# A change to a kernel

A Trainium2 kernel in Tile for eight cores. Each change is traced through the code before it is run; then its result is given, and at the end why.

## The inputs

From the reference program:

~~~python
D_MODEL = 1024
BATCH = 1
SEQ = 512
DEPTH = 1
CHUNK = 64
N_MIXERS = 2
N_GDN_LAYERS = (DEPTH + N_MIXERS - 1) // N_MIXERS
N_SB_LAYERS = DEPTH // N_MIXERS
GDN_HEAD_DIM = 128
GDN_QK_HEADS = D_MODEL // GDN_HEAD_DIM
GDN_V_HEADS = 2 * GDN_QK_HEADS
GDN_KEY_DIM = GDN_QK_HEADS * GDN_HEAD_DIM
GDN_VAL_DIM = GDN_V_HEADS * GDN_HEAD_DIM
GDN_CONV_DIM = 2 * GDN_KEY_DIM + GDN_VAL_DIM
GDN_IN_DIM = GDN_CONV_DIM + GDN_VAL_DIM + 2 * GDN_V_HEADS
CONV_WIDTH = 4
SB_HEAD_DIM = 64
SB_HEADS = D_MODEL // SB_HEAD_DIM
Q_BLOCK = 128
FFN_HIDDEN = -(-(8 * D_MODEL) // (3 * 256)) * 256
EPS = 1e-6
kernel_name = "hybrid_gdn_stickbreaking_trunk"
_drawn_inputs = setup_float32
def setup_float32(seed: int = 0) -> dict:
    key = jax.random.key(0)
    ks = jax.random.split(key, 20)
    nrm = jax.random.normal
    f32 = jnp.float32
    x = nrm(ks[0], (BATCH, SEQ, D_MODEL), f32)
    gdn_w_in = nrm(ks[1], (N_GDN_LAYERS, D_MODEL, GDN_IN_DIM), f32) * D_MODEL ** -0.5
    gdn_conv_w = nrm(ks[2], (N_GDN_LAYERS, GDN_CONV_DIM, CONV_WIDTH), f32) * CONV_WIDTH ** -0.5
    gdn_a_log = jnp.log(jax.random.uniform(ks[3], (N_GDN_LAYERS, GDN_V_HEADS), f32, 1.0, 16.0))
    dt = jnp.exp(jax.random.uniform(ks[4], (N_GDN_LAYERS, GDN_V_HEADS), f32,
                                    math.log(1e-3), math.log(1e-1)))
    gdn_dt_bias = dt + jnp.log(-jnp.expm1(-dt))
    gdn_norm_w = 1.0 + 0.02 * nrm(ks[5], (N_GDN_LAYERS, GDN_HEAD_DIM), f32)
    gdn_w_out = nrm(ks[6], (N_GDN_LAYERS, GDN_VAL_DIM, D_MODEL), f32) * GDN_VAL_DIM ** -0.5
    sb_w_qkv = nrm(ks[7], (N_SB_LAYERS, D_MODEL, 3 * D_MODEL), f32) * D_MODEL ** -0.5
    sb_w_o = nrm(ks[8], (N_SB_LAYERS, D_MODEL, D_MODEL), f32) * D_MODEL ** -0.5
    mix_norm_w = 1.0 + 0.02 * nrm(ks[9], (DEPTH, D_MODEL), f32)
    ffn_norm_w = 1.0 + 0.02 * nrm(ks[10], (DEPTH, D_MODEL), f32)
    ffn_w_gate = nrm(ks[11], (DEPTH, D_MODEL, FFN_HIDDEN), f32) * D_MODEL ** -0.5
    ffn_w_up = nrm(ks[12], (DEPTH, D_MODEL, FFN_HIDDEN), f32) * D_MODEL ** -0.5
    ffn_w_down = nrm(ks[13], (DEPTH, FFN_HIDDEN, D_MODEL), f32) * FFN_HIDDEN ** -0.5
    final_norm_w = 1.0 + 0.02 * nrm(ks[14], (D_MODEL,), f32)
    return {"x": x, "gdn_w_in": gdn_w_in, "gdn_conv_w": gdn_conv_w, "gdn_a_log": gdn_a_log,
            "gdn_dt_bias": gdn_dt_bias, "gdn_norm_w": gdn_norm_w, "gdn_w_out": gdn_w_out,
            "sb_w_qkv": sb_w_qkv, "sb_w_o": sb_w_o, "mix_norm_w": mix_norm_w,
            "ffn_norm_w": ffn_norm_w, "ffn_w_gate": ffn_w_gate, "ffn_w_up": ffn_w_up,
            "ffn_w_down": ffn_w_down, "final_norm_w": final_norm_w}
def setup_float32(seed=0):
    import zlib
    import numpy as np
    out = dict(_drawn_inputs(seed))
    spreads = {}
    factors = {'gdn_norm_w': 4.45, 'mix_norm_w': 2.993, 'ffn_norm_w': 4.415, 'final_norm_w': 2.871}
    for name, (base, spread) in spreads.items():
        noise = np.random.default_rng([zlib.crc32(name.encode()), seed]).standard_normal(out[name].shape)
        drawn = base * np.exp(spread * noise) if base else spread * noise
        out[name] = __import__('jax').numpy.asarray(drawn.astype(out[name].dtype))
    for name, factor in factors.items():
        out[name] = (out[name] * factor).astype(out[name].dtype)
    return out
def setup_inputs():
    return {k: jnp.asarray(v).astype(jnp.bfloat16) for k, v in setup_float32(0).items()}
~~~

## The kernel

This version passes the check below. Parts that the changes do not touch are left out, as marked.

~~~python
from concourse import mybir, masks
import concourse.bass as bass
from concourse.kernels.custom_comms import mesh
AF = mybir.ActivationFunctionType
ALU = mybir.AluOpType
BF = mybir.dt.bfloat16
F32 = mybir.dt.float32
G8 = [list(range(8))]
EPS = 1e-6
ALL = ("core_a", "core_b", "hbm")
def input_shard_spec():
    return {
        "ffn_w_gate": (None, None, ALL),
        "ffn_w_up": (None, None, ALL),
        "ffn_w_down": (None, ALL, None),
    }
def bc(ap, axis, n):
    a = ap.unsqueeze(axis)
    shp = list(a.shape)
    shp[axis] = n
    return a.broadcast_to(shp)
def kernel(tc, ins, outs):
    nc = tc.nc
    V, S, P, T = nc.vector, nc.scalar, nc.gpsimd, nc.tensor
    x = ins["x"][0]
    w_in = ins["gdn_w_in"][0].rearrange("(k p) n -> p k n", p=128)
    with tc.sbuf_pool(name="sb", bufs=1) as sb, tc.psum_pool(name="ps", bufs=8) as pp:
        def tl(shape, dt, name, tag=None):
            if tag:
                return sb.tile(shape, dt, name=name, tag=tag)
            return sb.tile(shape, dt, name=name)
        def bank(name, dt=F32, shape=None, tag="t"):
            return pp.tile(shape or [128, 512], dt, name=name, tag=tag, bufs={"t": 4, "f": 3, "s": 1}[tag])
# ... lines 34 to 36 left out
        for n in range(4):
            nc.sync.dma_start(xt[n][:], x[n * 128 : (n + 1) * 128, :])
        nc.scalar.dma_start(mxn[:], ins["mix_norm_w"][0].rearrange("(k p) -> k p", p=128))
        pid = nc.sync.partition_id()
        wk = tl([128, 8, 128], BF, "wk", "wk")
        wq = tl([128, 8, 128], BF, "wq", "wq")
        wv = tl([128, 8, 256], BF, "wv", "wv")
        wz = tl([128, 8, 256], BF, "wz", "wz")
        wba = tl([128, 8, 4], BF, "wba")
        cw = tl([128, 4, 4], BF, "cw")
        dt_b = tl([128, 2], BF, "dt_b")
        al_b = tl([128, 2], BF, "al_b")
        cv = ins["gdn_conv_w"][0]
        nc.sync.dma_start(wk[:], w_in[:, :, bass.ds(pid * 128 + 1024, 128)])
        nc.sync.dma_start(cw[:, 1, :], cv[bass.ds(pid * 128 + 1024, 128), :])
        nc.sync.dma_start(wba[:, :, 0:2], w_in[:, :, bass.ds(pid * 2 + 6144, 2)])
        nc.sync.dma_start(wba[:, :, 2:4], w_in[:, :, bass.ds(pid * 2 + 6160, 2)])
        nc.sync.dma_start(dt_b[:], ins["gdn_dt_bias"][0:1, bass.ds(pid * 2, 2)].partition_broadcast(128))
        nc.sync.dma_start(al_b[:], ins["gdn_a_log"][0:1, bass.ds(pid * 2, 2)].partition_broadcast(128))
        nc.sync.dma_start(wv[:], w_in[:, :, bass.ds(pid * 256 + 2048, 256)])
        nc.sync.dma_start(cw[:, 2:4, :], cv[bass.ds(pid * 256 + 2048, 256), :].rearrange("(v p) j -> p v j", p=128))
        nc.sync.dma_start(wq[:], w_in[:, :, bass.ds(pid * 128, 128)])
        nc.sync.dma_start(cw[:, 0, :], cv[bass.ds(pid * 128, 128), :])
        nc.sync.dma_start(wz[:], w_in[:, :, bass.ds(pid * 256 + 4096, 256)])
        nc.sync.dma_start(nrm[0:8, :], ins["ffn_norm_w"][0].rearrange("(k p) -> k p", p=128))
        nc.sync.dma_start(nrm[8:16, :], ins["final_norm_w"].rearrange("(k p) -> k p", p=128))
        nc.sync.dma_start(nrm[16:17, :], ins["gdn_norm_w"][0:1, :])
        xo = tl([64, 1024], BF, "xo")
        nc.sync.dma_start(xo[:], x[bass.ds(pid * 64, 64), :])
        wo = tl([128, 16, 1024], BF, "wo")
        for i in range(4):
            nc.sync.dma_start(wo[:, 4 * i : 4 * i + 4, :], ins["gdn_w_out"][0, 512 * i : 512 * i + 512, :].rearrange("(k p) n -> p k n", p=128))
        wg = tl([128, 8, 352], BF, "wg")
        wu = tl([128, 8, 352], BF, "wu")
        wd = tl([128, 3, 1024], BF, "wd")
        nc.sync.dma_start(wg[:], ins["ffn_w_gate"][0].rearrange("(k p) n -> p k n", p=128))
        nc.sync.dma_start(wu[:], ins["ffn_w_up"][0].rearrange("(k p) n -> p k n", p=128))
        nc.sync.dma_start(wd[:, 0:2, :], ins["ffn_w_down"][0, 0:256, :].rearrange("(k p) n -> p k n", p=128))
        nc.sync.dma_start(wd[0:96, 2, :], ins["ffn_w_down"][0, 256:352, :])
        HS = [slice(0, 64), slice(64, 128)]
        E = mybir.EngineType
        v42 = lambda t: t.rearrange("p (n h) -> p n h", h=2)
        idb = tl([128, 128], BF, "idb")
# ... lines 80 to 88 left out
        ones = tl([128, 128], BF, "ones")
# ... lines 90 to 95 left out
        pj = tl([128, 4, 515], BF, "pj")
        rb = tl([128, 512], F32, "rb")
        psm = bank("psm", tag="s")
        pba = psm[:, 0:16].rearrange("p (n c) -> p n c", c=4)
        pst = psm[:, 32:64]
        def mkdg(eng, g):
            eng.tensor_tensor(dg[:, g], bc(idb[:], 1, 4), bc(cw[:, g, :], 2, 128), ALU.mult)
        def proj(gi, w, tag="f"):
            p = bank("pproj", tag=tag)
            for k in range(8):
                T.matmul(p[:], w[:, k, :], hT[:, k, :], start=(k == 0), stop=(k == 7))
            V.tensor_tensor(pj[:, gi, 3:515], p[:], rb[:], ALU.mult)
        def dummy(n):
            for _ in range(n):
                T.matmul(pwarm[:], warm[:, 0:128], warm[:], start=True, stop=True)
        b16 = tl([128, 128], BF, "b16")
        b32 = tl([128, 128], BF, "b32")
        def blockdiag(b, n):
            nb_ = 128 // n
            P.memset(b[:], 1.0)
            v = b[:].rearrange("p (a f) -> p a f", f=n)
            P.affine_select(out=v, in_=v, compare_op=ALU.is_ge, fill=0.0, base=0, pattern=[[-n, nb_], [0, n]], channel_multiplier=1)
            P.affine_select(out=v, in_=v, compare_op=ALU.is_ge, fill=0.0, base=n - 1, pattern=[[n, nb_], [0, n]], channel_multiplier=-1)
        with tc.manual_schedule(engines={E.PE, E.Activation, E.DVE, E.Pool}):
# ... lines 120 to 140 left out
            def xtr(n):
                for k in range(8):
                    T.transpose(pt[n // 2, k // 4][:, k % 4, (n % 2) * 128 : (n % 2) * 128 + 128], xt[n][:, k * 128 : (k + 1) * 128], idb[:])
            def xsq(n):
                junk = sb.tile([128, 1024], BF, name="junk", bufs=1)
                S.activation(junk[:], xt[n][:], AF.Square, scale=1.0 / 32, accum_out=ssx[:, n : n + 1])
            def xr(a, b):
                P.tensor_scalar(ssx[:, a:b], ssx[:, a:b], EPS, None, ALU.add)
                P.tensor_tensor(rx[:, a:b], ssx[:, a:b], mhalf[:, a:b], ALU.pow)
            def xev(eng, hf, k):
                cs = slice(hf * 256, hf * 256 + 256)
                src = pt[hf, k // 4][:, k % 4, :]
                if eng is S:
                    S.activation(hT[:, k, cs], src, AF.Copy, scale=nw[:, 20 + k : 21 + k])
                else:
                    V.tensor_scalar(hT[:, k, cs], src, nw[:, 20 + k : 21 + k], None, ALU.mult)
            xtr(0)
            T.transpose(pnw[:, 20:28], mxn[:], idb[0:8, 0:8])
            junk0 = tl([128, 1024], BF, "junk0")
            V.scalar_tensor_tensor(junk0[:], xt[0][:], 1.0 / 1024, xt[0][:], ALU.mult, ALU.mult, accum_out=ssx[:, 0:1])
            V.tensor_copy(nw[:, 20:28], pnw[:, 20:28])
            xtr(1)
            P.tensor_tensor(Lb[:], BDb[:], Ub[:], ALU.subtract)
            P.memset(mi[:], 0.0)
            P.memset(ms[:], 0.0)
            for hs in HS:
                P.affine_select(out=ms[hs], in_=ms[hs], compare_op=ALU.is_gt, fill=-30000.0, base=0, pattern=[[-1, 64]], channel_multiplier=1)
            for k in range(8):
                xev(V, 0, k)
            xsq(1)
            xtr(2)
            xtr(3)
            xsq(2)
            for hs in HS:
                P.affine_select(out=mi[hs], in_=mi[hs], compare_op=ALU.is_ge, fill=-30000.0, base=0, pattern=[[1, 64]], channel_multiplier=-1)
            xr(0, 3)
            for k in range(4):
                xev(V, 1, k)
            xsq(3)
            xr(3, 4)
            for hs in HS:
                P.tensor_copy(L64[hs], Lb[hs, hs])
            for k in range(4, 8):
                xev(S, 1, k)
            V.tensor_copy(rxh[:], rx[:])
            V.tensor_tensor(rxl[:], rx[:], rxh[:], ALU.subtract)
            mkdg(V, 1)
            for hs in HS:
                P.tensor_copy(U64[hs], Ub[hs, hs])
            P.memset(halfb[:], 0.0)
            P.memset(halfb[0:64, 0, :], 1.0)
# ... lines 192 to 195 left out
            def kproj(hf, ks):
                cs = slice(hf * 256, hf * 256 + 256)
                for k in ks:
                    T.matmul(pk_[:, cs], wk[:, k, :], hT[:, k, cs], start=(k == 0), stop=(k == 7))
            def baproj(hf):
                for n in (2 * hf, 2 * hf + 1):
                    for k in range(8):
                        T.matmul(pba[:, n, :], hT[:, k, n * 128 : (n + 1) * 128], wba[:, k, :], start=(k == 0), stop=(k == 7))
            def rbmm(ns):
                for n in ns:
                    T.matmul(prb[:, n * 128 : (n + 1) * 128], rxh[:, n : n + 1].broadcast_to([128, 128]), idb[:], start=True, stop=False)
                    T.matmul(prb[:, n * 128 : (n + 1) * 128], rxl[:, n : n + 1].broadcast_to([128, 128]), idb[:], start=False, stop=True)
# ... lines 208 to 238 left out
            lb = tl([128, 2, 8], BF, "lb")
            V.scalar_tensor_tensor(v42(gb[:]), v42(sp[:, 0:8]), -1.0, bc(eA[:], 1, 4), ALU.mult, ALU.mult)
            gL = tl([128, 8, 64], BF, "gL")
            gU = tl([128, 8, 64], BF, "gU")
            st = tl([128, 7, 8], F32, "st")
            V.tensor_scalar(st[:, 5], sp[:, 8:16], -1.0, None, ALU.mult)
            V.tensor_scalar(lb[:, 0], sp[:, 8:16], -1.0, None, ALU.mult)
            V.tensor_tensor(lb[:, 1], st[:, 5], lb[:, 0], ALU.subtract)
            V.tensor_tensor(gL[:], bc(L64[:], 1, 8), bc(gb[:], 2, 64), ALU.mult)
            P.tensor_tensor(gU[:], bc(U64[:], 1, 8), bc(gb[:], 2, 64), ALU.mult)
            V.scalar_tensor_tensor(v42(g[:]), v42(sp[:, 0:8]), -1.0, bc(eA[:], 1, 4), ALU.mult, ALU.mult)
            V.tensor_tensor(gl[:], g[:], gb[:], ALU.subtract)
            blockdiag(b16, 16)
            blockdiag(b32, 32)
            pck = bank("pck")
            kth = tl([128, 512], F32, "kth")
            kT = tl([128, 512], BF, "kT")
            sqk = tl([128, 512], BF, "sqk")
            c0, c1 = slice(0, 256), slice(256, 512)
            bv = [bank("pv0"), None]
            def vproj(h, ks):
                for k in ks:
                    T.matmul(bv[h][:], wv[:, k, 128 * h : 128 * h + 128], hT[:, k, :], start=(k == 0), stop=(k == 7))
            for hf in range(2):
                cs = slice(hf * 256, hf * 256 + 256)
                for j in range(4):
                    T.matmul(pck[:, cs], dg[:, 1, j, :], pj[:, 1, hf * 256 + j : hf * 256 + j + 256], start=(j == 0), stop=(j == 3))
            for i in range(2):
                T.matmul(pEs[:], idb[:], bc(lb[:, i], 2, 64), start=False, stop=False)
            vproj(0, range(0, 2))
            T.matmul(pEs[:], Ub[:], gL[:], start=False, stop=True)
# ... lines 270 to 292 left out
            for n in range(4):
                for c in range(2):
                    ks = kT[:, n * 128 + c * 64 : n * 128 + c * 64 + 64]
                    T.matmul(pKK[HS[c], n, :], ks, ks, start=True, stop=True)
            for n in range(4):
                T.matmul(psk[:, n : n + 1], sqk[:, n * 128 : (n + 1) * 128], ones[:, 0:1], start=True, stop=True)
            pkr = bank("pkr", BF, [128, 4, 128])
            for n in range(4):
                T.transpose(pkr[:, n, :], kT[:, n * 128 : (n + 1) * 128], idb[:])
            bv[1] = bank("pv1", tag="f")
            vproj(1, range(0, 5))
            Esv = Es[:].rearrange("p (n h) j -> p n h j", h=2)
            V.tensor_scalar(rk2[:], psk[:], -1.0, -4 * EPS, ALU.mult, ALU.add)
            V.reciprocal(rk2[:], rk2[:])
            def mkN(i):
                for n in (2 * i, 2 * i + 1):
                    V.scalar_tensor_tensor(Ns[i][:, 2 * (n % 2) : 2 * (n % 2) + 2, :], bc(pKK[:, n, :], 1, 2), rk2[:, n : n + 1], Esv[:, n], ALU.mult, ALU.mult)
            mkN(0)
            mkN(1)
            Ei = tl([128, 4, 2, 64], BF, "Ei")
            kr = tl([128, 4, 128], BF, "kr")
            id64 = tl([128, 64], BF, "id64")
            m16 = tl([128, 64], BF, "m16")
            m32 = tl([128, 64], BF, "m32")
            m64 = tl([128, 64], BF, "m64")
            exb = tl([128, 7, 8], BF, "exb")
            nbg = tl([128, 8], BF, "nbg")
            qraw = tl([128, 512], F32, "qraw")
            vraw = [tl([128, 512], F32, f"vraw{h}") for h in range(2)]
            S.activation(vraw[0][:], bv[0][:], AF.Copy)
            S.activation(kr[:], pkr[:], AF.Copy)
            S.activation(Ei[:].rearrange("p n h j -> p (n h) j"), pEi[:], AF.Exp)
            S.activation(ex[:].rearrange("p a b -> p (a b)"), st[:].rearrange("p a b -> p (a b)"), AF.Exp)
            S.preload_act_table_set("silu_and_others")
            V.tensor_copy(exb[:].rearrange("p a b -> p (a b)"), ex[:].rearrange("p a b -> p (a b)"))
            V.tensor_tensor(v42(nbg[:]), v42(ex[:, 6]), bc(rk2[:], 2, 2), ALU.mult)
            mplus = tl([128, 4], F32, "mplus")
            P.memset(mplus[:], 0.5)
            for hs in HS:
                P.tensor_copy(m16[hs], b16[hs, hs])
                P.tensor_copy(id64[hs], idb[hs, hs])
                P.tensor_tensor(m32[hs], b32[hs, hs], b16[hs, hs], ALU.subtract)
                P.tensor_tensor(m64[hs], ones[hs, hs], b32[hs, hs], ALU.subtract)
            mkdg(P, 2)
            mkdg(P, 3)
            def mm(out, lhsT, rhs, start=True, stop=True):
                for m in range(4):
                    for c in range(2):
                        T.matmul(out[HS[c], m, :], lhsT[HS[c], m, :], rhs[HS[c], m, :], start=start, stop=(start or m == 3))
            def pb(name, dt=F32):
                return bank(name, dt, [128, 4, 64])
            D = [dict(N=Ns[i]) for i in range(2)]
            kd = tl([128, 8, 128], BF, "kd")
            kbn = tl([128, 8, 128], BF, "kbn")
            def tstep(name, f, eng, add=None):
                def run():
                    ps_ = []
                    for i in range(2):
                        p = pb("p" + name)
                        f(p, D[i])
                        ps_.append(p)
                    for i in range(2):
                        t = tl([128, 4, 64], BF, f"{name}_{i}")
                        if add == "I":
                            V.tensor_tensor(t[:], ps_[i][:], bc(id64[:], 1, 4), ALU.add)
                        elif add:
                            V.tensor_tensor(t[:], ps_[i][:], D[i][add][:], ALU.add)
                        elif eng[i] == "S":
                            S.activation(t[:], ps_[i][:], AF.Copy)
                        else:
                            V.tensor_copy(t[:], ps_[i][:])
                        D[i][name] = t
                return run
            def first():
                ps_ = []
                for i in range(2):
# ... lines 369 to 371 left out
                    for m in range(4):
                        for c in range(2):
                            T.transpose(pNT[HS[c], m, :], Ns[i][HS[c], m, :], idb[HS[c], HS[c]])
                    for nm in ("N16", "T1", "N16T", "NT", "B32T", "B64T"):
                        d[nm] = tl([128, 4, 64], BF, f"{nm}_{i}")
                    V.tensor_tensor(d["N16"][:], Ns[i][:], bc(m16[:], 1, 4), ALU.mult)
                    V.tensor_tensor(d["N16T"][:], pNT[:], bc(m16[:], 1, 4), ALU.mult)
                for i in range(2):
                    S.activation(D[i]["NT"][:], ps_[i][:], AF.Copy)
                for i in range(2):
                    d = D[i]
                    V.tensor_tensor(d["T1"][:], d["N16"][:], bc(id64[:], 1, 4), ALU.add)
                for i in range(2):
                    P.tensor_tensor(D[i]["B32T"][:], D[i]["NT"][:], bc(m32[:], 1, 4), ALU.mult)
            def pool2(h):
                P.tensor_tensor(pj[:, 2 + h, 3:515], vraw[h][:], rb[:], ALU.mult)
            def pool3():
                for i in range(2):
                    P.tensor_tensor(D[i]["B64T"][:], D[i]["NT"][:], bc(m64[:], 1, 4), ALU.mult)
                P.tensor_scalar(rk[:], rk2[:], -1.0, None, ALU.mult)
                P.tensor_tensor(rk[:], rk[:], mplus[:], ALU.pow)
            def e_q():
                S.activation(qraw[:], bq[0][:], AF.Copy)
                mkdg(P, 0)
                P.tensor_tensor(pj[:, 0, 3:515], qraw[:], rb[:], ALU.mult)
            bq = []
            def u_q(ks):
                def f():
                    if not bq:
                        bq.append(bank("pq", tag="f"))
                    for k in ks:
                        T.matmul(bq[0][:], wq[:, k, :], hT[:, k, :], start=(k == 0), stop=(k == 7))
                return f
            def e_kd(m):
                S.activation(kd[:, m, :], kr[:, m // 2, :], AF.Copy, scale=ex[:, 4, m : m + 1])
            W1 = tl([128, 8, 128], BF, "W1")
            W2 = tl([128, 8, 64], BF, "W2")
            GT = tl([128, 8, 128], BF, "GT")
            BT = tl([128, 8, 64], BF, "BT")
            def mmw(p, lhsT, rhs, i, start=True):
                for m in range(4):
                    for c in range(2):
                        T.matmul(p[HS[c], m, :], lhsT[HS[c], m, :], rhs[HS[c], 4 * i + m, :], start=start, stop=(start or m == 3))
            def w1(i):
                p = bank("pW1", F32, [128, 4, 128])
                mmw(p, D[i]["T5"], kd, i)
                S.activation(W1[:, 4 * i : 4 * i + 2, :], p[:, 0:2], AF.Copy)
                V.tensor_copy(W1[:, 4 * i + 2 : 4 * i + 4, :], p[:, 2:4])
            def w2(i):
                p = pb("pW2")
                mmw(p, D[i]["T5"], ATf, i)
                S.activation(W2[:, 4 * i : 4 * i + 4, :], p[:], AF.Copy)
            def gt(i):
                p = bank("pGT", F32, [128, 4, 128])
                T.matmul(p[:], idb[:], W1[:, 4 * i : 4 * i + 4, :], start=True, stop=False)
                mmw(p, D[i]["X2"], W1, i, start=False)
                S.activation(GT[:, 4 * i : 4 * i + 2, :], p[:, 0:2], AF.Copy)
                V.tensor_copy(GT[:, 4 * i + 2 : 4 * i + 4, :], p[:, 2:4])
            def bt(i):
                p = pb("pBT")
                mmw(p, D[i]["X2"], W2, i)
                V.tensor_tensor(BT[:, 4 * i : 4 * i + 4, :], p[:], W2[:, 4 * i : 4 * i + 4, :], ALU.add)
            crit = [
                first,
                tstep("P2", lambda p, d: mm(p, d["N16T"], d["N16"]), "VS"),
                tstep("P2T", lambda p, d: mm(p, d["N16"], d["N16T"]), "SV"),
                tstep("P4", lambda p, d: mm(p, d["P2T"], d["P2"]), "VS"),
                tstep("P4T", lambda p, d: mm(p, d["P2"], d["P2T"]), "SV"),
                tstep("T2", lambda p, d: mm(p, d["P2T"], d["T1"]), "V", "T1"),
                tstep("P8T", lambda p, d: mm(p, d["P4"], d["P4T"]), "V", "I"),
                tstep("T3", lambda p, d: mm(p, d["P4T"], d["T2"]), "V", "T2"),
                tstep("T4", lambda p, d: mm(p, d["P8T"], d["T3"]), "VS"),
                tstep("T4T", lambda p, d: mm(p, d["T3"], d["P8T"]), "SV"),
                tstep("X", lambda p, d: mm(p, d["B32T"], d["T4"]), "VS"),
                tstep("T5", lambda p, d: mm(p, d["T4T"], d["X"]), "V", "T4"),
                tstep("X2", lambda p, d: mm(p, d["B64T"], d["T5"]), "VS"),
            ]
            dE = tl([128, 8, 64], BF, "dE")
            qT = tl([128, 512], BF, "qT")
            qr = tl([128, 4, 128], BF, "qr")
            AT = tl([128, 4, 2, 64], BF, "AT")
            ATf = AT[:].rearrange("p n h j -> p (n h) j")
            sqq = tl([128, 512], BF, "sqq")
            s2 = tl([128, 4], F32, "s2")
            sq = tl([128, 4], F32, "sq")
# ... lines 457 to 460 left out
            B = {}
            def u_qconv():
                B["pcq"] = p = bank("pcq", tag="f")
                for j in range(4):
                    T.matmul(p[:], dg[:, 0, j, :], pj[:, 0, j : j + 512], start=(j == 0), stop=(j == 3))
            def e_qconv():
                S.activation(qT[:], B["pcq"][:], AF.Silu)
            def u_qk():
                B["pQK"] = p = bank("pQK", F32, [128, 4, 64], "f")
                for n in range(4):
                    for c in range(2):
                        cs = slice(n * 128 + c * 64, n * 128 + c * 64 + 64)
                        T.matmul(p[HS[c], n, :], kT[:, cs], qT[:, cs], start=True, stop=True)
                B["pqr"] = p = bank("pqr", BF, [128, 4, 128], "f")
                for n in range(4):
                    T.transpose(p[:, n, :], qT[:, n * 128 : (n + 1) * 128], idb[:])
            qk_s = tl([128, 4, 64], BF, "qk_s")
            def e_qk():
                S.activation(qk_s[:], B["pQK"][:], AF.Copy)
                S.activation(qr[:], B["pqr"][:], AF.Copy)
                P.tensor_tensor(sqq[:], qT[:], qT[:], ALU.mult)
                P.tensor_tensor(AT[:], bc(qk_s[:], 2, 2), Ei[:], ALU.mult)
            def u_psq():
                for n in range(4):
                    T.matmul(psm[:, 128 + n : 129 + n], sqq[:, n * 128 : (n + 1) * 128], ones[:, 0:1], start=True, stop=True)
            def e_psq():
                V.tensor_scalar(s2[:], psm[:, 128:132], EPS, 16384.0, ALU.add, ALU.mult)
                V.reciprocal(s2[:], s2[:])
                V.tensor_scalar(sq[:], s2[:], 128.0, None, ALU.mult)
                P.tensor_tensor(sq[:], sq[:], mplus[:], ALU.pow)
            def e_v(h):
                S.activation(vraw[h][:], bv[h][:], AF.Copy)
            def u_v1(ks):
                def f():
                    if bv[1] is None:
                        bv[1] = bank("pv1", tag="f")
                    vproj(1, ks)
                return f
            def u_vconv(half):
                def f():
                    B["pvc", half] = p = bank("pvc", F32, [128, 2, 2, 128], "f")
                    for h in range(2):
                        for n2 in range(2):
                            n = half * 2 + n2
                            for j in range(4):
                                T.matmul(p[:, n2, h, :], pj[:, 2 + h, n * 128 + j : n * 128 + j + 128], dg[:, 2 + h, j, :], start=(j == 0), stop=(j == 3))
                return f
            def e_vconv(half):
                if half == 0:
                    V.tensor_tensor(v42(vsc[:]), v42(ex[:, 5]), bc(rk[:], 2, 2), ALU.mult)
                S.activation(vh[:, half * 2 : half * 2 + 2], B["pvc", half][:], AF.Silu)
                ms_ = slice(4 * half, 4 * half + 4)
                P.tensor_tensor(vb[:, ms_], vh[:, half * 2 : half * 2 + 2].rearrange("p n h d -> p (n h) d"), bc(vsc[:, ms_], 2, 128), ALU.mult)
            def u_z(n, part):
                def f():
                    if part == 0:
                        B["pz", n] = bank("pz", F32, [128, 256], "f")
                    for k in range(4 * part, 4 * part + 4):
                        T.matmul(B["pz", n][:], hT[:, k, n * 128 : (n + 1) * 128], wz[:, k, :], start=(k == 0), stop=(k == 7))
                return f
            def e_z(n):
                S.activation(sz[:, n, :], B["pz", n][:], AF.Silu, scale=rx[:, n : n + 1])
                P.tensor_tensor(sz[:, n, :], sz[:, n, :], sq[:, n : n + 1].broadcast_to([128, 256]), ALU.mult)
            nop = lambda: None
            def u_nw():
                pnw = B["pnw"] = bank("pnw2", BF, [128, 28], "f")
                T.transpose(pnw[:, 0:17], nrm[:], idb[0:17, 0:17])
            def seq(*fs):
                def f():
                    for g_ in fs:
                        g_()
                return f
            kds = lambda *ms_: (lambda: [e_kd(m) for m in ms_])
            fill = [
                (nop, lambda: pool2(0)),
                (u_v1(range(5, 8)), lambda: e_v(1)),
                (u_q(range(0, 3)), seq(lambda: pool2(1), pool3)),
                (nop, nop),
                (u_q(range(3, 6)), kds(0, 1)),
                (u_vconv(0), lambda: e_vconv(0)),
                (u_q(range(6, 8)), seq(e_q, kds(2, 3))),
                (nop, kds(4, 5)),
                (u_vconv(1), seq(lambda: e_vconv(1), kds(6, 7))),
                (nop, nop),
                (u_qconv, e_qconv),
                (nop, nop),
                (u_qk, e_qk),
            ]
            pend = nop
            for c_, (uu, ee) in zip(crit, fill):
                c_()
                pend()
                uu()
                pend = ee
            pend()
            QT = tl([128, 2, 8, 64], BF, "QT")
            MT = tl([128, 2, 8, 128], BF, "MT")
            def op_M(i, c, eng):
                p = bank("pMT", F32, [128, 4, 128])
                for m in range(4):
                    T.matmul(p[:, m, :], kbn[HS[c], 4 * i + m, :], GT[HS[c], 4 * i + m, :], start=True, stop=True)
                o_ = MT[:, c, 4 * i : 4 * i + 4, :]
                if eng is V:
                    V.tensor_copy(o_, p[:])
                else:
                    S.activation(o_, p[:], AF.Copy)
            def op_Q(i, c):
                p = bank("pQT", F32, [128, 4, 64], "f")
                for m in range(4):
                    mm_ = 4 * i + m
                    T.matmul(p[:, m, :], qr[HS[c], mm_ // 2, :], dE[HS[c], mm_, :], start=True, stop=False)
                    T.matmul(p[:, m, :], kbn[HS[c], mm_, :], BT[HS[c], mm_, :], start=False, stop=True)
                S.activation(QT[:, c, 4 * i : 4 * i + 4, :], p[:], AF.Copy)
# ... lines 574 to 579 left out
            GV = {}
            def op_GV(ch):
                if ch > 6:
                    return
                n, c = ch // 2, ch % 2
                GV[ch] = p = bank("pGV", F32, [128, 2, 128])
                for h in range(2):
                    T.matmul(p[:, h, :], GT[HS[c], 2 * n + h, :], vb[HS[c], 2 * n + h, :], start=(h == 0), stop=(ch == 0 and h == 1))
            def chain(ch):
                n, c = ch // 2, ch % 2
                hist.append(list(Ss))
                if ch == 7:
                    return
                p = GV[ch]
                if ch > 0:
                    for h in range(2):
                        T.matmul(p[:, h, :], MT[:, c, 2 * n + h, :], Ss[h][:], start=False, stop=(h == 1))
                for h in range(2):
                    m = 2 * n + h
                    Sn = sb.tile([128, 128], BF, name=f"S{h}_{ch}")
                    if ch > 0:
                        V.scalar_tensor_tensor(Sn[:], Ss[h][:], ex[:, 2 + c, m : m + 1], p[:, h, :], ALU.mult, ALU.add)
                    else:
                        V.tensor_copy(Sn[:], p[:, h, :])
                    Ss[h] = Sn
                if ch >= 1:
                    op_GV(ch + 2)
            def outmm(n):
                B["po", n] = po = bank("po", F32, [128, 2, 128], "f" if n < 2 else "t")
                for h in range(2):
                    for c in range(2):
                        T.matmul(po[HS[c], h, :], BT[HS[c], 2 * n + h, :], vb[HS[c], 2 * n + h, :], start=(h == 0), stop=(n == 0 and c == 0 and h == 1))
                for c in range(2):
                    if n == 0 and c == 0:
                        continue
                    for h in range(2):
                        T.matmul(po[HS[c], h, :], QT[:, c, 2 * n + h, :], hist[2 * n + c][h][:], start=False, stop=(h == 1))
            def outa(n):
                po = B["po", n]
                for h in range(2):
                    m = 2 * n + h
                    jk = sb.tile([128, 128], BF, name="jk", bufs=2)
                    S.activation(jk[:], po[:, h, :], AF.Square, accum_out=oss[:, m : m + 1])
                ms2 = slice(2 * n, 2 * n + 2)
                V.tensor_scalar(orr[:, ms2], oss[:, ms2], s2[:, n : n + 1], EPS, ALU.mult, ALU.add)
                P.tensor_tensor(orr[:, ms2], orr[:, ms2], mhalf[:, 0:2], ALU.pow)
            def outb(n):
                po = B["po", n]
                for h in range(2):
                    m = 2 * n + h
                    V.scalar_tensor_tensor(og[:, m, :], po[:, h, :], orr[:, m : m + 1], sz[:, n, h * 128 : h * 128 + 128], ALU.mult, ALU.mult)
            def outc(n):
                p = bank("poT", BF, [128, 2, 128])
                for h in range(2):
                    T.transpose(p[:, h, :], og[:, 2 * n + h, :], idb[:])
                S.activation(oT[:, :, n * 128 : (n + 1) * 128], p[:], AF.Copy, scale=nw[:, 16:17])
            z = lambda n, part: u_z(n, part)()
            def dummy2(n):
                p = bank("pwarm2", tag="f")
                for _ in range(n):
                    T.matmul(p[:], warm[:, 0:128], warm[:], start=True, stop=True)
            P.tensor_tensor(kbn[:].rearrange("p (n h) d -> p n h d", h=2), bc(kr[:], 2, 2), bc(v42(nbg[:]), 3, 128), ALU.mult)
            P.tensor_tensor(dE[:], bc(id64[:], 1, 8), bc(exb[:, 0], 2, 64), ALU.mult)
            w1(0)
            w1(1)
            u_psq()
            gt(0)
            w2(0)
            z(0, 0)
            op_GV(0)
            op_GV(1)
            op_M(0, 1, V)
            op_M(0, 0, S)
            e_psq()
            z(0, 1)
            gt(1)
            u_nw()
            V.tensor_copy(nw[:, 0:17], B["pnw"][:, 0:17])
            chain(0)
            op_GV(2)
            bt(0)
            w2(1)
            e_z(0)
            chain(1)
            op_Q(0, 1)
            z(1, 0)
            chain(2)
            op_M(1, 0, S)
            z(1, 1)
            chain(3)
            op_M(1, 1, S)
            op_Q(0, 0)
            e_z(1)
            chain(4)
            bt(1)
            outmm(0)
            z(2, 0)
            outa(0)
            chain(5)
            op_Q(1, 0)
            z(2, 1)
            outmm(1)
            chain(6)
            e_z(2)
            op_Q(1, 1)
            outa(1)
            outb(0)
            chain(7)
            z(3, 0)
            outmm(2)
            outb(1)
            outmm(3)
            outa(2)
            outa(3)
            z(3, 1)
            outc(0)
            e_z(3)
            outc(1)
            outb(2)
            outb(3)
            outc(2)
            outc(3)
            dummy2(4)
            S.preload_act_table_set("sqrt_and_others")
        oA = tl([128, 8, 2, 64], BF, "oA")
        mesh.tile_mesh_alltoall_device(tc, oA[:], oT[:], "R p h (S t) -> S p R h t", replica_groups=G8)
        epsb = tl([128, 1], F32, "epsb")
        P.memset(epsb[:], EPS)
        with tc.manual_schedule(engines={E.PE, E.Activation, E.DVE}):
            pxo = bank("pxo", BF, [128, 8, 64], "f")
            for k in range(8):
                T.transpose(pxo[:, k, :], xo[:, k * 128 : (k + 1) * 128], idb[0:64, 0:64])
            xoT = tl([128, 8, 64], BF, "xoT")
            S.activation(xoT[:], pxo[:], AF.Copy)
            x1 = tl([128, 8, 64], F32, "x1")
            x2 = tl([128, 8, 64], F32, "x2")
# ... lines 716 to 722 left out
            def normmm(j):
                for c in (2 * j, 2 * j + 1):
                    T.matmul(pn[:], ones[:], sqx[:, c, :], start=(c == 0), stop=(c == 7))
# ... lines 726 to 755 left out
        with tc.manual_schedule(engines={E.PE, E.Activation, E.DVE}):
# ... lines 757 to 760 left out
            def gmm(i, w, p, ks):
                n = 128 if i < 2 else 96
                for k in ks:
                    T.matmul(p[0:n, :].rearrange("p (r t) -> p r t", t=64), w[:, k, i * 128 : i * 128 + n], h2A[k // 2][:, :, k % 2, :], start=(k == 0), stop=(k == 7))
# ... lines 765 to 768 left out
            def gate(i):
                n = 128 if i < 2 else 96
                gmm(*grp[2 * i], range(2, 8))
                tg = sb.tile([128, 512], F32, name="tg", bufs=1)
                sg_[i] = sb.tile([128, 512], BF, name="sg", bufs=1)
                sr_[i] = sb.tile([128, 512], BF, name="sr", bufs=2)
                V.tensor_tensor(tg[0:n, :], grp[2 * i][2][0:n, :], rAf[0:n, :], ALU.mult)
                S.activation(sg_[i][0:n, :], tg[0:n, :], AF.Silu)
                V.tensor_tensor(sr_[i][0:n, :], sg_[i][0:n, :], rbf[0:n, :], ALU.mult)
            def up(i):
                n = 128 if i < 2 else 96
                gmm(*grp[2 * i + 1], range(2, 8))
                V.tensor_tensor(act[0:n, i, :], grp[2 * i + 1][2][0:n, :], sr_[i][0:n, :], ALU.mult)
# ... lines 782 to 788 left out
            def down(c, is_):
                if c not in py:
                    py[c] = bank("py")
                for i in is_:
                    n = 128 if i < 2 else 96
                    T.matmul(py[c][:], wd[0:n, i, c * 128 : (c + 1) * 128], act[0:n, i, :], start=(i == 0), stop=(i == 2))
            def dev(c):
                if c % 2 == 0:
                    V.tensor_copy(yb[c // 2][:, c % 2, :], py[c][:])
                else:
                    S.activation(yb[c // 2][:, c % 2, :], py[c][:], AF.Copy)
# ... lines 800 to 818 left out
            def ysum(j):
                js = slice(2 * j, 2 * j + 2)
                p2 = bank("p2", F32, [128, 2, 64], "f")
                for r in range(8):
                    T.matmul(p2[:], idb[:], yA[j][:, r], start=(r == 0), stop=(r == 7))
                V.tensor_tensor(x2[:, js], p2[:], x1[:, js], ALU.add)
                S.activation(sqy[:, js], x2[:, js], AF.Square)
                V.tensor_tensor(y2[:, js], x2[:, js], bc(nw[:, 8 + 2 * j : 10 + 2 * j], 2, 64), ALU.mult)
            def yfin(j):
                for c in (2 * j, 2 * j + 1):
                    for a in range(2):
                        T.matmul(pnc[HS[a], :], sqy[:, c, :], ones[:, 0:1], start=(c == 0), stop=(c == 7))
                for c in (2 * j, 2 * j + 1):
                    T.transpose(pf_[(c % 4) // 2][HS[c // 4], c % 2, :], y2[:, c, :], idb[:])
# ... lines 833 to 856 left out
~~~

## The check

Each version is built for the chip and then run in the instruction-level simulator with its race detector on. The run must end, and the outputs must be finite and agree with the reference within bounds. A version can fail by a data race, a semaphore race, a deadlock, NaN or inf, wrong values, a read of memory that it has not written, or a refusal by the build. The simulator fills memory that was never written with NaN and refuses most reads of bytes that still belong to an earlier tile. Tile gives a tile its slot at its first write; tiles of one tag take their slots in the order in which the code first writes them, while other ready work may be reordered; a deadlock over slots is found when the kernel is built.

## Change 1, to the kernel above

~~~diff
--- before.py
+++ after.py
@@ -53,10 +53,10 @@
         nc.sync.dma_start(wba[:, :, 2:4], w_in[:, :, bass.ds(pid * 2 + 6160, 2)])
         nc.sync.dma_start(dt_b[:], ins["gdn_dt_bias"][0:1, bass.ds(pid * 2, 2)].partition_broadcast(128))
         nc.sync.dma_start(al_b[:], ins["gdn_a_log"][0:1, bass.ds(pid * 2, 2)].partition_broadcast(128))
+        nc.sync.dma_start(cw[:, 2:4, :], cv[bass.ds(pid * 256 + 2048, 256), :].rearrange("(v p) j -> p v j", p=128))
+        nc.sync.dma_start(cw[:, 0, :], cv[bass.ds(pid * 128, 128), :])
         nc.sync.dma_start(wv[:], w_in[:, :, bass.ds(pid * 256 + 2048, 256)])
-        nc.sync.dma_start(cw[:, 2:4, :], cv[bass.ds(pid * 256 + 2048, 256), :].rearrange("(v p) j -> p v j", p=128))
         nc.sync.dma_start(wq[:], w_in[:, :, bass.ds(pid * 128, 128)])
-        nc.sync.dma_start(cw[:, 0, :], cv[bass.ds(pid * 128, 128), :])
         nc.sync.dma_start(wz[:], w_in[:, :, bass.ds(pid * 256 + 4096, 256)])
         nc.sync.dma_start(nrm[0:8, :], ins["ffn_norm_w"][0].rearrange("(k p) -> k p", p=128))
         nc.sync.dma_start(nrm[8:16, :], ins["final_norm_w"].rearrange("(k p) -> k p", p=128))
@@ -173,6 +173,8 @@
             xsq(2)
             for hs in HS:
                 P.affine_select(out=mi[hs], in_=mi[hs], compare_op=ALU.is_ge, fill=-30000.0, base=0, pattern=[[1, 64]], channel_multiplier=-1)
+            blockdiag(b16, 16)
+            blockdiag(b32, 32)
             xr(0, 3)
             for k in range(4):
                 xev(V, 1, k)
@@ -248,8 +250,20 @@
             P.tensor_tensor(gU[:], bc(U64[:], 1, 8), bc(gb[:], 2, 64), ALU.mult)
             V.scalar_tensor_tensor(v42(g[:]), v42(sp[:, 0:8]), -1.0, bc(eA[:], 1, 4), ALU.mult, ALU.mult)
             V.tensor_tensor(gl[:], g[:], gb[:], ALU.subtract)
-            blockdiag(b16, 16)
-            blockdiag(b32, 32)
+            mkdg(P, 2)
+            mkdg(P, 3)
+            id64 = tl([128, 64], BF, "id64")
+            m16 = tl([128, 64], BF, "m16")
+            m32 = tl([128, 64], BF, "m32")
+            m64 = tl([128, 64], BF, "m64")
+            mplus = tl([128, 4], F32, "mplus")
+            P.memset(mplus[:], 0.5)
+            for hs in HS:
+                P.tensor_copy(m16[hs], b16[hs, hs])
+                P.tensor_copy(id64[hs], idb[hs, hs])
+                P.tensor_tensor(m32[hs], b32[hs, hs], b16[hs, hs], ALU.subtract)
+                P.tensor_tensor(m64[hs], ones[hs, hs], b32[hs, hs], ALU.subtract)
+            mkdg(P, 0)
             pck = bank("pck")
             kth = tl([128, 512], F32, "kth")
             kT = tl([128, 512], BF, "kT")
@@ -309,32 +323,23 @@
                     V.scalar_tensor_tensor(Ns[i][:, 2 * (n % 2) : 2 * (n % 2) + 2, :], bc(pKK[:, n, :], 1, 2), rk2[:, n : n + 1], Esv[:, n], ALU.mult, ALU.mult)
             mkN(0)
             mkN(1)
+            V.tensor_tensor(pj[:, 2, 3:515], bv[0][:], rb[:], ALU.mult)
             Ei = tl([128, 4, 2, 64], BF, "Ei")
             kr = tl([128, 4, 128], BF, "kr")
-            id64 = tl([128, 64], BF, "id64")
-            m16 = tl([128, 64], BF, "m16")
-            m32 = tl([128, 64], BF, "m32")
-            m64 = tl([128, 64], BF, "m64")
             exb = tl([128, 7, 8], BF, "exb")
             nbg = tl([128, 8], BF, "nbg")
-            qraw = tl([128, 512], F32, "qraw")
-            vraw = [tl([128, 512], F32, f"vraw{h}") for h in range(2)]
-            S.activation(vraw[0][:], bv[0][:], AF.Copy)
             S.activation(kr[:], pkr[:], AF.Copy)
             S.activation(Ei[:].rearrange("p n h j -> p (n h) j"), pEi[:], AF.Exp)
             S.activation(ex[:].rearrange("p a b -> p (a b)"), st[:].rearrange("p a b -> p (a b)"), AF.Exp)
             S.preload_act_table_set("silu_and_others")
             V.tensor_copy(exb[:].rearrange("p a b -> p (a b)"), ex[:].rearrange("p a b -> p (a b)"))
             V.tensor_tensor(v42(nbg[:]), v42(ex[:, 6]), bc(rk2[:], 2, 2), ALU.mult)
-            mplus = tl([128, 4], F32, "mplus")
-            P.memset(mplus[:], 0.5)
-            for hs in HS:
-                P.tensor_copy(m16[hs], b16[hs, hs])
-                P.tensor_copy(id64[hs], idb[hs, hs])
-                P.tensor_tensor(m32[hs], b32[hs, hs], b16[hs, hs], ALU.subtract)
-                P.tensor_tensor(m64[hs], ones[hs, hs], b32[hs, hs], ALU.subtract)
-            mkdg(P, 2)
-            mkdg(P, 3)
+            P.tensor_scalar(rk[:], rk2[:], -1.0, None, ALU.mult)
+            P.tensor_tensor(rk[:], rk[:], mplus[:], ALU.pow)
+            kbn = tl([128, 8, 128], BF, "kbn")
+            P.tensor_tensor(kbn[:].rearrange("p (n h) d -> p n h d", h=2), bc(kr[:], 2, 2), bc(v42(nbg[:]), 3, 128), ALU.mult)
+            dE = tl([128, 8, 64], BF, "dE")
+            P.tensor_tensor(dE[:], bc(id64[:], 1, 8), bc(exb[:, 0], 2, 64), ALU.mult)
             def mm(out, lhsT, rhs, start=True, stop=True):
                 for m in range(4):
                     for c in range(2):
@@ -343,7 +348,6 @@
                 return bank(name, dt, [128, 4, 64])
             D = [dict(N=Ns[i]) for i in range(2)]
             kd = tl([128, 8, 128], BF, "kd")
-            kbn = tl([128, 8, 128], BF, "kbn")
             def tstep(name, f, eng, add=None):
                 def run():
                     ps_ = []
@@ -383,17 +387,11 @@
                     V.tensor_tensor(d["T1"][:], d["N16"][:], bc(id64[:], 1, 4), ALU.add)
                 for i in range(2):
                     P.tensor_tensor(D[i]["B32T"][:], D[i]["NT"][:], bc(m32[:], 1, 4), ALU.mult)
-            def pool2(h):
-                P.tensor_tensor(pj[:, 2 + h, 3:515], vraw[h][:], rb[:], ALU.mult)
             def pool3():
                 for i in range(2):
                     P.tensor_tensor(D[i]["B64T"][:], D[i]["NT"][:], bc(m64[:], 1, 4), ALU.mult)
-                P.tensor_scalar(rk[:], rk2[:], -1.0, None, ALU.mult)
-                P.tensor_tensor(rk[:], rk[:], mplus[:], ALU.pow)
             def e_q():
-                S.activation(qraw[:], bq[0][:], AF.Copy)
-                mkdg(P, 0)
-                P.tensor_tensor(pj[:, 0, 3:515], qraw[:], rb[:], ALU.mult)
+                V.tensor_tensor(pj[:, 0, 3:515], bq[0][:], rb[:], ALU.mult)
             bq = []
             def u_q(ks):
                 def f():
@@ -446,7 +444,6 @@
                 tstep("T5", lambda p, d: mm(p, d["T4T"], d["X"]), "V", "T4"),
                 tstep("X2", lambda p, d: mm(p, d["B64T"], d["T5"]), "VS"),
             ]
-            dE = tl([128, 8, 64], BF, "dE")
             qT = tl([128, 512], BF, "qT")
             qr = tl([128, 4, 128], BF, "qr")
             AT = tl([128, 4, 2, 64], BF, "AT")
@@ -465,6 +462,7 @@
                     T.matmul(p[:], dg[:, 0, j, :], pj[:, 0, j : j + 512], start=(j == 0), stop=(j == 3))
             def e_qconv():
                 S.activation(qT[:], B["pcq"][:], AF.Silu)
+                P.tensor_tensor(sqq[:], qT[:], qT[:], ALU.mult)
             def u_qk():
                 B["pQK"] = p = bank("pQK", F32, [128, 4, 64], "f")
                 for n in range(4):
@@ -478,8 +476,7 @@
             def e_qk():
                 S.activation(qk_s[:], B["pQK"][:], AF.Copy)
                 S.activation(qr[:], B["pqr"][:], AF.Copy)
-                P.tensor_tensor(sqq[:], qT[:], qT[:], ALU.mult)
-                P.tensor_tensor(AT[:], bc(qk_s[:], 2, 2), Ei[:], ALU.mult)
+                V.tensor_tensor(AT[:], bc(qk_s[:], 2, 2), Ei[:], ALU.mult)
             def u_psq():
                 for n in range(4):
                     T.matmul(psm[:, 128 + n : 129 + n], sqq[:, n * 128 : (n + 1) * 128], ones[:, 0:1], start=True, stop=True)
@@ -488,8 +485,8 @@
                 V.reciprocal(s2[:], s2[:])
                 V.tensor_scalar(sq[:], s2[:], 128.0, None, ALU.mult)
                 P.tensor_tensor(sq[:], sq[:], mplus[:], ALU.pow)
-            def e_v(h):
-                S.activation(vraw[h][:], bv[h][:], AF.Copy)
+            def e_v1():
+                V.tensor_tensor(pj[:, 3, 3:515], bv[1][:], rb[:], ALU.mult)
             def u_v1(ks):
                 def f():
                     if bv[1] is None:
@@ -519,7 +516,11 @@
                         T.matmul(B["pz", n][:], hT[:, k, n * 128 : (n + 1) * 128], wz[:, k, :], start=(k == 0), stop=(k == 7))
                 return f
             def e_z(n):
+                e_za(n)
+                e_zb(n)
+            def e_za(n):
                 S.activation(sz[:, n, :], B["pz", n][:], AF.Silu, scale=rx[:, n : n + 1])
+            def e_zb(n):
                 P.tensor_tensor(sz[:, n, :], sz[:, n, :], sq[:, n : n + 1].broadcast_to([128, 256]), ALU.mult)
             nop = lambda: None
             def u_nw():
@@ -532,19 +533,19 @@
                 return f
             kds = lambda *ms_: (lambda: [e_kd(m) for m in ms_])
             fill = [
-                (nop, lambda: pool2(0)),
-                (u_v1(range(5, 8)), lambda: e_v(1)),
-                (u_q(range(0, 3)), seq(lambda: pool2(1), pool3)),
+                (u_v1(range(5, 8)), nop),
+                (u_q(range(0, 3)), e_v1),
+                (u_q(range(3, 6)), pool3),
+                (u_q(range(6, 8)), nop),
+                (u_vconv(0), seq(e_q, kds(0, 1))),
+                (nop, lambda: e_vconv(0)),
+                (u_vconv(1), kds(2, 3)),
+                (nop, lambda: e_vconv(1)),
+                (u_qconv, seq(e_qconv, kds(4, 5))),
                 (nop, nop),
-                (u_q(range(3, 6)), kds(0, 1)),
-                (u_vconv(0), lambda: e_vconv(0)),
-                (u_q(range(6, 8)), seq(e_q, kds(2, 3))),
-                (nop, kds(4, 5)),
-                (u_vconv(1), seq(lambda: e_vconv(1), kds(6, 7))),
-                (nop, nop),
-                (u_qconv, e_qconv),
-                (nop, nop),
-                (u_qk, e_qk),
+                (u_qk, seq(e_qk, kds(6, 7))),
+                (u_z(0, 0), nop),
+                (u_z(0, 1), nop),
             ]
             pend = nop
             for c_, (uu, ee) in zip(crit, fill):
@@ -605,7 +606,7 @@
                 if ch >= 1:
                     op_GV(ch + 2)
             def outmm(n):
-                B["po", n] = po = bank("po", F32, [128, 2, 128], "f" if n < 2 else "t")
+                B["po", n] = po = bank("po", F32, [128, 2, 128], "f" if n < 1 else "t")
                 for h in range(2):
                     for c in range(2):
                         T.matmul(po[HS[c], h, :], BT[HS[c], 2 * n + h, :], vb[HS[c], 2 * n + h, :], start=(h == 0), stop=(n == 0 and c == 0 and h == 1))
@@ -638,66 +639,64 @@
                 p = bank("pwarm2", tag="f")
                 for _ in range(n):
                     T.matmul(p[:], warm[:, 0:128], warm[:], start=True, stop=True)
-            P.tensor_tensor(kbn[:].rearrange("p (n h) d -> p n h d", h=2), bc(kr[:], 2, 2), bc(v42(nbg[:]), 3, 128), ALU.mult)
-            P.tensor_tensor(dE[:], bc(id64[:], 1, 8), bc(exb[:, 0], 2, 64), ALU.mult)
             w1(0)
             w1(1)
+            w2(0)
+            e_za(0)
+            w2(1)
+            z(1, 0)
+            gt(0)
             u_psq()
-            gt(0)
-            w2(0)
-            z(0, 0)
+            z(1, 1)
+            bt(0)
             op_GV(0)
             op_GV(1)
             op_M(0, 1, V)
+            chain(0)
             op_M(0, 0, S)
+            gt(1)
             e_psq()
-            z(0, 1)
-            gt(1)
+            e_zb(0)
+            z(2, 0)
+            op_GV(2)
+            e_za(1)
+            e_zb(1)
+            chain(1)
             u_nw()
             V.tensor_copy(nw[:, 0:17], B["pnw"][:, 0:17])
-            chain(0)
-            op_GV(2)
-            bt(0)
-            w2(1)
-            e_z(0)
-            chain(1)
+            op_M(1, 0, S)
+            bt(1)
+            chain(2)
             op_Q(0, 1)
-            z(1, 0)
-            chain(2)
-            op_M(1, 0, S)
-            z(1, 1)
+            op_M(1, 1, S)
             chain(3)
-            op_M(1, 1, S)
             op_Q(0, 0)
-            e_z(1)
             chain(4)
-            bt(1)
             outmm(0)
-            z(2, 0)
+            z(2, 1)
             outa(0)
+            op_Q(1, 0)
             chain(5)
-            op_Q(1, 0)
-            z(2, 1)
+            e_z(2)
             outmm(1)
+            z(3, 0)
+            op_Q(1, 1)
             chain(6)
-            e_z(2)
-            op_Q(1, 1)
             outa(1)
+            z(3, 1)
+            outmm(2)
             outb(0)
+            e_z(3)
             chain(7)
-            z(3, 0)
-            outmm(2)
-            outb(1)
             outmm(3)
             outa(2)
+            outb(1)
             outa(3)
-            z(3, 1)
             outc(0)
-            e_z(3)
             outc(1)
             outb(2)
+            outc(2)
             outb(3)
-            outc(2)
             outc(3)
             dummy2(4)
             S.preload_act_table_set("sqrt_and_others")
~~~

### Trace

1. Hunks in order.
 - DMA queue: the loads of `cw[:, 2:4]` and `cw[:, 0]` go ahead of `wv`.
 - `blockdiag(b16/b32)` moves up on Pool.
 - `mkdg(P, 2/3/0)`, `id64`, `m16/m32/m64` and `mplus` move before `pck`.
 - `pj[:, 2]` is now written by VectorE from `bv[0]`; `vraw` and `qraw` go away.
 - `rk`, `kbn` and `dE` are computed by Pool before the crit loop.
 - `pool2` is gone, and `pool3` loses `rk`. `e_q` and the new `e_v1` are VectorE reads of PSUM.
 - `sqq` moves to `e_qconv`, and `AT` moves to VectorE.
 - `e_z` splits into `e_za` and `e_zb`.
 - `fill` is reordered and takes `u_z(0, *)`.
 - `po` for n=1 moves from tag "f" to "t", and the tail order is new.

2. DMA and Pool constants. Does Pool read `cw` before it is loaded? `mkdg` reads `cw[:, g, :]` and `idb`, and Tile puts a wait on the load that wrote those bytes. The loads wait on no compute, so Pool cannot close a cycle through them. `m16[hs]` reads `b16[hs, hs]`, which is written earlier on Pool and in the same partitions. `ones`, `idb`, `L64` and `Ub` are allocated earlier; the write of `ones` lies in left-out lines. `dg[:, 0]`, `dg[:, 2]` and `dg[:, 3]` are disjoint from the `dg[:, 1]` that `pck` reads. SBUF shrinks by three 2 KiB fp32 tiles.

3. Operand legality. `V.tensor_tensor(pj[:, 2, 3:515], bv[0][:], rb[:], ...)` has one PSUM input and one SBUF input, and the output is bf16 in SBUF. The Trainium skill's PSUM page allows VectorE one PSUM tensor input. The same holds for `e_v1` and `e_q`. `AT` reads `qk_s` and `Ei`, both in SBUF from partition 0. The moved Pool work (`kbn`, `dE`, `rk`, `sqq`) touches only SBUF tiles.

4. Names and first writes. `rk[:]` is now used before the loop. Its allocation is in left-out lines, so its place cannot be seen. Its operands are ready: `rk2` comes from `V.reciprocal`, and `mplus` is memset earlier. -1·rk2 = 1/(psk+4·EPS) is positive, so `pow` with 0.5 gives no NaN. `kbn` reads `kr` (ScalarE) and `nbg` (VectorE), both emitted above it. `dE` reads `id64` and `exb`, likewise. Can Pool's wait for `nbg` loop back? VectorE reaches `nbg` after `pj[:, 2]`, which needs `pv0`, and after `exb`, which needs ScalarE's `ex`. Neither needs a later Pool instruction in the printed code. The last `vproj(0)` trips are left out, but the old `vraw[0]` copy read the full bank at nearly this point.

5. The fill loop, trip by trip, where `pend` runs one trip later.
 - Trip 0 finishes `pv1`. Trip 1 opens `pq`.
 - Trip 2 runs `e_v1` (releases `pv1`). Trip 3 runs `pool3` and finishes `pq`.
 - Trip 4 opens `pvc` 0: it reads `pj[:, 2]` (pre-loop) and `pj[:, 3]` (trip 2), with `dg[:, 2:4]` ready.
 - Trip 5 runs `e_q` (releases `pq`). Trip 6 runs `e_vconv(0)` with `rk` ready, then opens `pvc` 1.
 - Trip 8 runs `e_vconv(1)`, then `pcq` reads `pj[:, 0]` from trip 5.
 - Trip 9 runs `e_qconv`. Trip 10 opens `pQK` and `pqr`.
 - Trip 11 runs `e_qk` and opens `pz` 0; trip 12 finishes it.

 Tag "f" has 3 slots. At most `pv1`+`pq`, `pq`+`pvc`, or `pQK`+`pqr` are open at once. Every release is emitted before the count would reach 4. `kd` 0..7 is complete after trip 11.

6. Tail, tag "t" (4 slots). `pW1` twice, `pW2` twice, `pGT` 0 and `pBT` 0 each drain at once. Then come GV0, GV1, M01, `chain(0)`, M00, GT1, GV2 and `chain(1)`. Question: does GV2, the fourth tile after GV1, wait for GV1's slot? GV1 is released only in `chain(1)`, whose matmuls follow GV2 on PE. Under strict rotation that is a deadlock.

7. Test rotation against the old order: GV0, GV1, M01, M00, GT1, then `chain(0)`. There GT1 is four after GV0. VectorE's copy of GT1 precedes `chain(0)`'s copies of GV0, so strict rotation would have stuck the passing version. Tile allocates from a free pool, so only the count matters. At GV2 the live tile that cannot drain is GV1. M01, M00 and GT1 are emptied by copies already emitted, so a slot comes free. The suspicion closes on the count.

8. Rest of "t". `chain(1)` frees GV1 and opens GV3. With GV2 and GV3 held, M10 and BT1 use the other slots. `chain(2)` leaves GV3 and GV4; M11 fits. `chain(4)` leaves GV5 and GV6. `chain(5)` leaves GV6 only, since `op_GV(7)` returns. `outmm(1)` makes GV6 and po1; `chain(6)` frees GV6. `outmm(2)` and `outmm(3)` make po1, po2 and po3: three. `outb(1)` precedes `outc(0)`, so `poT` always has room. The maximum of undrainable tiles is 3.

9. Tail, tag "f". `pz0` drains in `e_za(0)` before `z(1, 0)`. `z(2, 0)` opens `pz2` while `pz1` is held: two. `e_za(1)` frees `pz1`, then `pnw2` passes through. `po0` joins `pz2`: two, and `op_Q(1, 0)` is the third and drains on ScalarE. `e_z(2)` frees `pz2` before `z(3, 0)`. Then po0 and `pz3` are held, with `op_Q(1, 1)` third. `outb(0)` and `e_z(3)` follow. No fourth is needed.

10. Dataflow of the tail.
 - `chain(1)` needs M(0,1), `chain(2)` M(0,0), `chain(4)` M(1,0), `chain(5)` M(1,1); all are emitted earlier.
 - GV4 needs `gt(1)`, which comes before `chain(2)` opens it.
 - `bt(0)` needs `w2(0)`, and `bt(1)` needs `w2(1)`: both earlier. `op_Q(1, *)` follows `bt(1)`.
 - `outmm(0)` needs Q(0,1) and hist[1]; `outmm(1)` hist[2], hist[3]; `outmm(2)` Q(1,*) and hist[4], hist[5]; `outmm(3)` hist[6], hist[7], the last appended in `chain(7)` just above.
 - `e_zb(0)` needs `sq`, from `e_psq` just before it. Each `outb(n)` follows its `e_zb(n)` and `outa(n)`; each `outc(n)` follows its `outb(n)` and the `nw` copy.

11. PSUM accumulation bits. `pz` accumulates across other work, but alone in its bank. `u_psq` uses start and stop per column in `psm` with no open printed group there. The interleaving of `z(1, 0)`, `gt(0)` and `z(1, 1)` touches different banks, so no start clears another group's bits.

12. Weighing. The riskiest access is GV2's slot while GV1 is held; the free-slot count closes it, supported by the old order of GT1 and GV0. The left-out `rk` and `ones` lines stay a small residue. No cycle, unwritten read or illegal operand was found, and the arithmetic is unchanged. The forecast is a pass.

Verdict before the run: it passes the check (chance of passing: 87 in 100).

### Result

The version passed the check.

## Why change 1 passed

A near version deadlocked:

~~~text
concourse.bass_interp.DeadlockException: Deadlock detected!
Tile pnw2_1058 (needed by I-1059, InstMatmult from kernel.py::524) is waiting for a slot of tag 'f' of pool 'ps' (bufs=3); all of that tag's slots are held by pz_1041, pz_889, pz_968.
If the tiles on a line above must be live at the same time, raise bufs= for their tag or give some of them another tag.
Core 0, ins I-1060, InstTensorCopy from kernel.py::658 deadlocked waiting for instruction I-1059, InstMatmult from kernel.py::524 to complete in instruction I-1060
Core 0, ins I-1062, InstMatmult from kernel.py::558 deadlocked waiting for instruction I-1059, InstMatmult from kernel.py::524 to start in instruction I-1062
[cut]
~~~

From that version to this one:

~~~diff
--- before.py
+++ after.py
@@ -517,5 +517,9 @@
                 return f
             def e_z(n):
+                e_za(n)
+                e_zb(n)
+            def e_za(n):
                 S.activation(sz[:, n, :], B["pz", n][:], AF.Silu, scale=rx[:, n : n + 1])
+            def e_zb(n):
                 P.tensor_tensor(sz[:, n, :], sz[:, n, :], sq[:, n : n + 1].broadcast_to([128, 256]), ALU.mult)
             nop = lambda: None
@@ -639,4 +643,5 @@
             w1(1)
             w2(0)
+            e_za(0)
             w2(1)
             z(1, 0)
@@ -652,15 +657,16 @@
             gt(1)
             e_psq()
+            e_zb(0)
             z(2, 0)
             op_GV(2)
+            e_za(1)
+            e_zb(1)
             chain(1)
             u_nw()
             V.tensor_copy(nw[:, 0:17], B["pnw"][:, 0:17])
             op_M(1, 0, S)
-            e_z(0)
             bt(1)
             chain(2)
             op_Q(0, 1)
-            e_z(1)
             op_M(1, 1, S)
             chain(3)
~~~

The change could most easily have broken on tag "f" of pool "ps", which has three slots. `fill` now opens `pz` 0 with `u_z(0, 0)`, and the tail opens `pz` 1 in `z(1, 0)` and `pz` 2 in `z(2, 0)`, all before `u_nw()` asks for `pnw2`.

In this version `e_za(0)` reads `pz` 0 before `z(1, 0)`, and `e_za(1)` reads `pz` 1 before `u_nw()`. Only `pz` 2 is then held, so `pnw2` finds a slot. The Silu needs `rx`, not `sq`; splitting off `e_zb`, which needs `sq` from `e_psq()`, lets the read of `pz` 0 come that early.

In the near version `e_z(0)` stood after `u_nw()` and `op_M(1, 0, S)`. The message says `pnw2_1058` waits for a slot while `pz_1041`, `pz_889` and `pz_968` hold all three. Under `manual_schedule`, the read that frees `pz` 0 stood behind the ScalarE copy in `op_M(1, 0, S)`, whose matmuls stood behind the `pnw2` transpose; I-1062 is likely one of those matmuls.

The deciding rule, from the message: tiles live together under one tag may not outnumber its bufs. The code shows that, when no other slot of the tag can come free, the reader freeing a slot must not be ordered behind the tile that wants it.

On a chip. No chip run of this version is shown, and a pass in the simulator leaves that open.

The trace in hindsight. The forecast was right. Step 9 decided it: it counted `pz1` and `pz2` together, had `e_za(1)` free `pz1`, and only then let `pnw2` through. That is the place where the near version stopped. Step 7 rests on an inference about slot allocation, drawn correctly from the old GT1 and GV0 order; the run's pass agrees with it. Step 2's "in the same partitions" is true but does not by itself order Pool's cores, since `m16[hs]` for the second half starts at partition 64. Step 4 left `rk` and step 2 left the write of `ones` to left-out lines; the pass settles both for the simulator.

To carry over. When a reordering starts more PSUM accumulations early, count the tiles of that tag still unread at each later first write, and, where they hold all its slots, check that the reader freeing a slot is not queued behind the tile that needs it.
